# A change to a kernel

A Trainium2 kernel in Tile. Each change is traced through the code before it is run; then its result is given, and at the end why.

## The inputs

From the reference program:

~~~python
D_MODEL = 1024
BATCH = 1
SEQ = 1024
DEPTH = 1
A_HEADS = 8
A_HEAD_DIM = 64
A_QK = A_HEADS * 2 * A_HEAD_DIM
A_V = A_HEADS * 2 * A_HEAD_DIM
Q_BLOCK = 128
M_HEADS = 4
M_INNER = D_MODEL
M_HEAD_DIM = M_INNER // M_HEADS
CONV_WIDTH = 4
CHUNK = 64
NUM_BUCKETS = 32
MAX_DISTANCE = 128
D_FF = 4 * D_MODEL
N_IN = 2 * A_QK + A_V + 4 * M_INNER + 2 * M_HEADS + 2 * D_MODEL
EPS = 1e-6
kernel_name = "hybrid_diffattn_mlstm_gated_block"
_drawn_inputs = setup_inputs
def setup_inputs(seed: int = 0) -> dict:
    key = jax.random.key(seed)
    ks = jax.random.split(key, 24)
    nrm = lambda k, shape, sc: jax.random.normal(k, shape, jnp.float32) * sc
    gain = lambda k, shape: 1.0 + 0.02 * jax.random.normal(k, shape, jnp.float32)
    return {
        "x": nrm(ks[0], (BATCH, SEQ, D_MODEL), 1.0),
        "c": nrm(ks[1], (BATCH, D_MODEL), 1.0),
        "w_ada": nrm(ks[2], (DEPTH, D_MODEL, 6 * D_MODEL), 0.5 * D_MODEL ** -0.5),
        "b_ada": nrm(ks[3], (DEPTH, 6 * D_MODEL), 0.02),
        "norm_mix_g": gain(ks[4], (DEPTH, D_MODEL)),
        "norm_ffn_g": gain(ks[5], (DEPTH, D_MODEL)),
        "w_in": nrm(ks[6], (DEPTH, D_MODEL, N_IN), D_MODEL ** -0.5),
        "b_igate": nrm(ks[7], (DEPTH, M_HEADS), 0.1),
        "b_fgate": jnp.linspace(3.0, 6.0, M_HEADS, dtype=jnp.float32)[None, :] + nrm(ks[8], (DEPTH, M_HEADS), 0.1),
        "qn_g": gain(ks[9], (DEPTH, A_HEAD_DIM)),
        "kn_g": gain(ks[10], (DEPTH, A_HEAD_DIM)),
        "lam_qk": nrm(ks[11], (DEPTH, 4, A_HEAD_DIM), 0.1),
        "subln_g": gain(ks[12], (DEPTH, 2 * A_HEAD_DIM)),
        "rel_table": nrm(ks[13], (NUM_BUCKETS, A_HEADS), 0.5),
        "conv_w": nrm(ks[14], (DEPTH, CONV_WIDTH, 2 * M_INNER), CONV_WIDTH ** -0.5),
        "conv_b": nrm(ks[15], (DEPTH, 2 * M_INNER), 0.02),
        "mhn_g": gain(ks[16], (DEPTH, M_HEAD_DIM)),
        "w_a": nrm(ks[17], (DEPTH, A_V, D_MODEL), A_V ** -0.5),
        "w_m": nrm(ks[18], (DEPTH, M_INNER, D_MODEL), M_INNER ** -0.5),
        "w_out": nrm(ks[19], (DEPTH, D_MODEL, D_MODEL), D_MODEL ** -0.5),
        "w_ff1": nrm(ks[20], (DEPTH, D_MODEL, D_FF), D_MODEL ** -0.5),
        "w_ff2": nrm(ks[21], (DEPTH, D_FF, D_MODEL), D_FF ** -0.5),
    }
def setup_inputs(seed=0):
    import zlib
    import numpy as np
    out = dict(_drawn_inputs(seed))
    spreads = {}
    factors = {'norm_mix_g': 8.0,
     'norm_ffn_g': 6.206,
     'b_igate': 64.0,
     'qn_g': 8.0,
     'kn_g': 8.0,
     'lam_qk': 6.873,
     'subln_g': 32.024,
     'rel_table': 2.852,
     'conv_b': 64.0,
     'mhn_g': 34.288}
    for name, (base, spread) in spreads.items():
        noise = np.random.default_rng([zlib.crc32(name.encode()), seed]).standard_normal(out[name].shape)
        drawn = base * np.exp(spread * noise) if base else spread * noise
        out[name] = __import__('jax').numpy.asarray(drawn.astype(out[name].dtype))
    for name, factor in factors.items():
        out[name] = (out[name] * factor).astype(out[name].dtype)
    return out
~~~

## The kernel

This version passes the check below. Parts that the changes do not touch are left out, as marked.

~~~python
import math
from contextlib import ExitStack
import concourse.bass as bass
import concourse.tile as tile
from concourse import mybir
from concourse._compat import with_exitstack
F32 = mybir.dt.float32
F32R = mybir.dt.float32r
BF16 = mybir.dt.bfloat16
AF = mybir.ActivationFunctionType
ALU = mybir.AluOpType
AX = mybir.AxisListType
PSUM = bass.MemoryType.PSUM
DRAM = bass.MemoryType.DRAM
P = 128
S = 1024
D = 1024
NT = S // P
KT = D // P
AH = 8
MH = 4
DFF = 4096
# ... lines 23 to 37 left out
):
    nc = tc.nc
    x2 = x[0]
    out2 = out[0]
    cp = ctx.enter_context(tc.tile_pool(name="cp", bufs=1))
    dp = ctx.enter_context(tc.tile_pool(name="dp", bufs=1, space=DRAM))
    wp = ctx.enter_context(tc.tile_pool(name="wp", bufs=2))
    xp = ctx.enter_context(tc.tile_pool(name="xp", bufs=4))
# ... lines 46 to 48 left out
    def wt(tag, shape, name, dt=F32):
        return sp.tile(shape, dt, name=name, tag=tag, bufs=BUFS[tag])
    def bank(tag, name):
        return pp.tile([P, 512], F32, name=name, tag=tag, bufs={"mm": 2, "pa": 3, "pb": 3}[tag])
# ... lines 53 to 57 left out
    xn_d = dp.tile([S, D], F32, name="xn_d")
# ... lines 59 to 67 left out
    class Params:
        def __init__(self, name, n):
            self.n, self.r = n, 0
            self.rows = wt("u", [n, P], name + "r")
            self.cols = cp.tile([P, n], F32, name=name)
        def add(self, src, n):
            r = self.r
            pin(nc.sync.dma_start(self.rows[r:r + n, 0:src.shape[-1]], src))
            self.r += n
            return self.cols[:, r:r + n]
        def turn(self):
            tp = bank("pb", "tp")
# ... lines 80 to 90 left out
    shf = cp.tile([P, 2, KT], F32, name="shf")
    gsf = cp.tile([P, KT], F32, name="gsf")
# ... lines 93 to 97 left out
    at = cp.tile([P, 3, 2, MH], F32, name="at")
    dec = cp.tile([P, 2, MH], F32, name="dec")
    turn = [0]
    def split_lo(dst, src, hi, pool=None):
        if pool is None:
            turn[0] += 1
            pool = turn[0] % 2
        return (nc.gpsimd if pool else nc.vector).tensor_tensor(dst, src, hi.bitcast(F32), op=ALU.subtract)
    def load_w(parts, n, pool=None, factor=None):
        hi = wp.tile([P, 2048], F32R, name="w_hi", tag="wh")
        lo = wp.tile([P, 2048], F32R, name="w_lo", tag="wl")
        for q, (src, sel) in enumerate(parts):
            st = wp.tile([P, 1024], F32, name="w_st", tag="ws", bufs=2)
            m = src.shape[1]
            nc.sync.dma_start(st.rearrange("p (n c) -> p n c", n=m), src)
            sv = st.rearrange("p (n c) -> p n c", n=m)
            if factor is not None:
                nc.vector.tensor_tensor(sv, sv, factor(q), op=ALU.mult)
            hv, lv = (sel(t.rearrange("p (n c) -> p n c", n=n)) for t in (hi, lo))
            nc.scalar.activation(hv, sv, AF.Copy)
            split_lo(lv, sv, hv, pool)
        return tuple(t.rearrange("p (n c) -> p n c", n=n) for t in (hi, lo))
    def rows_of(n):
        return [(lambda v, q=q: v[:, q * n // 2:(q + 1) * n // 2, :]) for q in range(2)]
    def load_cols(w, c0, pool=None, factor=None):
        src = w[:, c0:c0 + 256].rearrange("(k p) c -> p k c", p=P)
        return load_w([(f(src), f) for f in rows_of(KT)], KT, pool, factor)
    def mm3(o, ah, al, bh, bl, first, last):
        nc.tensor.matmul(o, lhsT=ah, rhs=bh, start=first, stop=False)
        nc.tensor.matmul(o, lhsT=ah, rhs=bl, start=False, stop=False)
        nc.tensor.matmul(o, lhsT=al, rhs=bh, start=False, stop=last)
    class ActX:
        def __init__(self, name):
            self.t = [[xp.tile([P, 4, S], F32R, name=f"{name}{r}{i}", tag="x") for i in range(2)] for r in range(2)]
        def at(self, k, t0, n):
            return tuple(self.t[r][k // 4][:, k % 4, t0:t0 + n] for r in range(2))
    class ActY:
        def __init__(self, name):
            self.h = [wt("r", [P, S], f"{name}h{k}", F32R) for k in range(8)]
            self.l = [wt("v" if k < 4 else "e", [P, S], f"{name}l{k}", F32R) for k in range(8)]
        def at(self, k, t0, n):
            return self.h[k][:, t0:t0 + n], self.l[k][:, t0:t0 + n]
# ... lines 140 to 151 left out
    def proj_tok(a, w, o, j):
        for k in range(KT):
            ah, al = a.at(k, j * P, P)
            mm3(o, ah, al, w[0][:, k, :], w[1][:, k, :], k == 0, k == KT - 1)
    def proj_feat(a, w, o, c0, t0, n=512):
        for k in range(KT):
            bh, bl = a.at(k, t0, n)
            mm3(o, w[0][:, k, c0:c0 + P], w[1][:, k, c0:c0 + P], bh, bl, k == 0, k == KT - 1)
    def feat_steps(a, get_w, c0, t0, tag, out):
        box = []
        def step(q):
            if not q:
                box.append(bank(tag, "ps"))
            w = get_w()
            for k in range(q * KT // 2, (q + 1) * KT // 2):
                bh, bl = a.at(k, t0, 512)
                mm3(box[0], w[0][:, k, c0:c0 + P], w[1][:, k, c0:c0 + P], bh, bl, k == 0, k == KT - 1)
            if q == 2 - 1:
                out(box[0])
        return [lambda q=q: step(q) for q in range(2)]
    def tok_steps(a, get_w, j, tag, out):
        box = []
        def step(t, q):
            if not box:
                box.append(bank(tag, "ps"))
            w = get_w()
            for k in range(q * KT // 1, (q + 1) * KT // 1):
                ah, al = a.at(k, (j + t) * P, P)
                mm3(box[0][:, t * 256:(t + 1) * 256], ah, al, w[0][:, k, :], w[1][:, k, :], k == 0, k == KT - 1)
            if t and q == 1 - 1:
                out(box[0])
        return [lambda t=t, q=q: step(t, q) for t in range(2) for q in range(1)]
    def once(load):
        box = []
        def get():
            if not box:
                box.append(load())
            return box[0]
        return get
    def rsqrt(dst, src, n, scale):
        nc.vector.tensor_scalar(dst, src, scale, EPS, op0=ALU.mult, op1=ALU.add)
        nc.gpsimd.tensor_tensor(dst, dst, nhalf[:, 0:n], op=ALU.pow)
    def rsqrt_newton(dst, src, n, scale):
        nt = cp.tile([P, 2, 16], F32, name="nt", tag="nt", bufs=2)
        aa, tt = nt[:, 0, 0:n], nt[:, 1, 0:n]
        nc.vector.tensor_scalar(aa, src, scale, EPS, op0=ALU.mult, op1=ALU.add)
        nc.scalar.activation(dst, aa, AF.Ln)
        nc.scalar.activation(dst, dst, AF.Exp, scale=-0.5)
        nc.vector.tensor_tensor(tt, dst, dst, op=ALU.mult)
        nc.vector.scalar_tensor_tensor(tt, tt, -0.5, aa, op0=ALU.mult, op1=ALU.mult)
        nc.vector.scalar_tensor_tensor(dst, tt, 1.5, dst, op0=ALU.add, op1=ALU.mult)
    def run(steps):
        for f in steps:
            f()
    def weave(main, filler):
        done = 0
        for i, f in enumerate(main):
            f()
            want = (i + 1) * len(filler) // len(main)
            run(filler[done:want])
            done = want
# ... lines 213 to 222 left out
    xs, tps = {}, {}
    def x_square(j):
        xt = xs[j] = wt("v", [P, D], "xt")
        nc.sync.dma_start(xt, x2[j * P:(j + 1) * P, :])
        jk = wt("f", [P, D], "jk", BF16)
        pin(nc.scalar.activation(jk, xt, AF.Square, accum_out=ssx[:, j:j + 1]))
# ... lines 229 to 232 left out
    def x_turn(j):
        xt = xs.pop(j)
# ... lines 235 to 239 left out
        for q, tp in enumerate(tps.pop(j)):
# ... lines 241 to 243 left out
    def load_mod(q, j):
        wa = wt("e", [P, 2, 512], "wa")
        src = w_ada[0, j * P:(j + 1) * P, 0:2048].rearrange("p (s c) -> p s c", s=2)
# ... lines 247 to 261 left out
    def modulate(q):
# ... lines 263 to 275 left out
        def step(n):
            m, k = n // 2, n % 2 * 2
            v = xT[q][m][:, k:k + 2, :]
            for i in range(2):
                kk = q * 4 + k + i
                vi, g, b = v[:, i, :], gsc[:, kk:kk + 1], shg[:, 0, kk:kk + 1]
                if q:
                    pin(nc.vector.tensor_scalar(vi, vi, g, b, op0=ALU.mult, op1=ALU.add))
                else:
                    pin(nc.scalar.activation(vi, vi, AF.Identity, bias=b, scale=g))
            hh, hl = (hT.t[r][q][:, k:k + 2, m * 256:(m + 1) * 256] for r in range(2))
            pin(nc.scalar.activation(hh, v, AF.Copy))
            run(rest[-1:])
            rest.append(lambda: pin(split_lo(hl, v, hh, n % 2 > 0)))
            if n == 7:
                run(rest[-1:])
        return [lambda n=n: step(n) for n in range(8)]
    gb = cp.tile([P, 8], F32, name="gb")
    def first_unit(mos, wgs):
# ... lines 295 to 297 left out
        def half(q, js=range(NT)):
            ks = range(q * 4, q * 4 + 4)
            for j in js:
# ... lines 301 to 310 left out
                if j % 4 == 3:
                    for k in ks:
                        b = hT.at(k, (j // 4) * 512, 512)
                        nc.tensor.matmul(
                            gps[j // 4][0:16, :], lhsT=wgs[:, k, :], rhs=b[0], start=k == 0, stop=False,
                            skip_group_check=True,
                        )
                        nc.tensor.matmul(
                            gps[j // 4][0:8, :], lhsT=wgs[:, k, 0:8], rhs=b[1], start=False, stop=k == KT - 1,
                            skip_group_check=True,
# ... lines 321 to 327 left out
    def ml_gates(gps):
# ... lines 329 to 332 left out
        tp = bank("pa", "tp")
# ... lines 334 to 351 left out
        for q in range(2):
            tp = bank("pb", "tp")
# ... lines 354 to 369 left out
        tp = bank("pb", "tp")
# ... lines 371 to 382 left out
        cs, tot, end = ll[:, 0], ll[:, 1], ll[:, 2]
        nc.vector.tensor_tensor(cold, cold, cs, op=ALU.subtract)
# ... lines 385 to 397 left out
    def ada_unit(u):
        c0 = 2048 + u * 256
        box = []
        def gather():
            ac = cp.tile([P, 256], F32, name="ac", tag="ac", bufs=1)
            box.append(ac)
            src = w_ada[0][:, c0:c0 + 256].rearrange("(k p) c -> p k c", p=P)
            for q in range(2):
                st = wp.tile([P, 1024], F32, name="w_st", tag="ws", bufs=2)
# ... lines 407 to 416 left out
        def total():
            ac = box[0]
# ... lines 419 to 426 left out
            else:
# ... lines 428 to 431 left out
                s0 = (u - 4) * 2
# ... lines 433 to 437 left out
    def gate_unit(i):
        dst = (sga_d, sgm_d)[i // 4]
# ... lines 440 to 446 left out
            feat_steps(hT, get_w, t * P, t0, "mm", lambda ps, t=t, t0=t0: out(ps, t, t0))
            for t in range(2) for t0 in (0, 512)
        ), [])
    def ml_v(h, vts):
        w = []
        def step(jj):
            if not w:
                w.append(next_w())
            ps = bank("mm", "vps")
            for t in range(2):
                proj_tok(hT, w[0], ps[:, t * 256:(t + 1) * 256], jj * 2 + t)
            vt = wt("v", [P, 2, 2, 258], "vt", F32R)
            psv = ps.rearrange("p (t d) -> p t d", t=2)
            nc.scalar.activation(vt[:, :, 0, 0:256], psv, AF.Copy)
            nc.vector.tensor_tensor(vt[:, :, 1, 0:256], psv, vt[:, :, 0, 0:256].bitcast(F32), op=ALU.subtract)
            nc.gpsimd.memset(vt[:, :, 0, 256:258].bitcast(F32), 1.0)
            nc.gpsimd.memset(vt[:, :, 1, 256:258].bitcast(F32), 0.0)
            vts.append(vt)
# ... lines 465 to 467 left out
        return sum((tok_steps(hT, get_w, 2 * jj, "mm", lambda ps: mos.append(out_gate(ps))) for jj in range(4)), [])
    def ml_qk(h, qk, kcs):
        w = {}
        def step(i, t):
            scl = (0.5, 0.5 / 16.0)[i]
            if i not in w:
                w[i] = next_w()
            ch = i * 8 + h * 2 + t
            u = wt("u", [P, S + 3], "u")
            nc.gpsimd.memset(u[:, 0:3], 0.0)
            for t0 in (0, 512):
                ps = bank("mm", "ups")
                proj_feat(hT, w[i], ps, t * P, t0)
                nc.scalar.copy(u[:, 3 + t0:3 + t0 + 512], ps)
            ac = wt("b", [P, S], "cv")
            nc.vector.tensor_scalar(
                ac, u[:, 0:S], cvw[:, 0, ch:ch + 1], cvb[:, ch:ch + 1], op0=ALU.mult, op1=ALU.add
            )
            for j in range(1, 4):
                nc.vector.scalar_tensor_tensor(
                    ac, u[:, j:j + S], cvw[:, j, ch:ch + 1], ac, op0=ALU.mult, op1=ALU.add
                )
            sg = wt("e", [P, S], "sl")
            nc.scalar.activation(sg, ac, AF.Tanh, scale=0.5)
            nc.vector.scalar_tensor_tensor(ac, sg, 1.0, ac, op0=ALU.add, op1=ALU.mult)
            qh = wt("r", [P, S], "qk_h", F32R)
            ql = wt("r", [P, S], "qk_l", F32R)
            nc.scalar.activation(qh, ac, AF.Copy, scale=scl)
            nc.vector.scalar_tensor_tensor(ql, ac, scl, qh.bitcast(F32), op0=ALU.mult, op1=ALU.subtract)
            qk.append((qh, ql))
            if i == 1:
                kcs.append(ac)
        return [lambda i=i, t=t: step(i, t) for i in range(2) for t in range(2)]
    def ml_core(h, qk, kcs, vts, mos):
        state = {}
        def weights(g):
# ... lines 504 to 519 left out
            st = bank("pa", "st")
# ... lines 521 to 543 left out
        def keys(g):
            tp = bank("pb", "tp")
# ... lines 546 to 579 left out
        def inter(g):
            ch = state.pop(("ch", g))
            it = state["it", g] = wt("f", [P, 2, 258], "it")
            for tt in range(2):
                ts_ = slice(g * 256 + tt * P, g * 256 + (tt + 1) * P)
# ... lines 585 to 609 left out
        def finish(g):
# ... lines 611 to 615 left out
            tp = bank("pa", "tp")
# ... lines 617 to 627 left out
        def step(f, g):
            return lambda: f(g)
# ... lines 630 to 639 left out
        return steps, [step(finish, 3)]
    def at_start():
        tc.keep_in_program_order(nc.scalar.preload_act_table_set("natural_log_exp_and_others"))
        nc.vector.scalar_tensor_tensor(gsf, shf[:, 1, :], 1.0, gffn, op0=ALU.add, op1=ALU.mult)
# ... lines 644 to 647 left out
        lsum = cp.tile([P, 2], F32, name="lsum")
        nc.vector.tensor_reduce(lsum, lv[:, :, 0, :], axis=AX.X, op=ALU.add)
        nc.scalar.activation(lsum, lsum, AF.Exp)
        nc.vector.tensor_tensor(nlam, lsum[:, 1:2], lsum[:, 0:1], op=ALU.subtract)
        nc.vector.tensor_scalar(nlam, nlam, -LAM_INIT, None, op0=ALU.add)
        nc.vector.tensor_scalar(subg, subg, 1.0 - LAM_INIT, None, op0=ALU.mult)
        relt = cp.tile([32, AH], F32, name="relt")
        nc.sync.dma_start(relt, rel_table)
        hot = wt("b", [32, S], "hot")
        nc.sync.dma_start(hot, k_hot)
        ub = wt("b", [AH, S], "ub")
        for q in range(2):
            bp = bank("pb", "bp")
            nc.tensor.matmul(bp[0:AH, :], lhsT=relt, rhs=hot[:, q * 512:(q + 1) * 512], start=True, stop=True)
            nc.scalar.mul(ub[:, q * 512:(q + 1) * 512], bp[0:AH, :], 8.0)
# ... lines 663 to 665 left out
        nc.sync.dma_start(ub_d[:, P - 1:S + P - 1], ub)
    def at_qk(h, hd):
        get_w = once(next_w)
        hd["raw"] = {}
        def out(ps, hf, jj):
            if jj == 0:
                hd["raw"][hf] = wt("u", [P, 4, 256], "raw")
            nc.scalar.copy(hd["raw"][hf][:, jj * 2:jj * 2 + 2, :], ps.rearrange("p (t c) -> p t c", t=2))
        return sum((
            tok_steps(hT, get_w, hf * 4 + jj * 2, "mm", lambda ps, hf=hf, jj=jj: out(ps, hf, jj))
            for hf in range(2) for jj in range(2)
        ), [])
    def at_v(h, vts):
        w = []
        def step(jj):
            if not w:
                w.append(next_w())
            ps = bank("mm", "vps")
            for t in range(2):
                proj_tok(hT, w[0], ps[:, t * 256:(t + 1) * 256], jj * 2 + t)
            vt = wt("v", [P, 4, 2, P], "va", F32R)
            psv = ps.rearrange("p (a d) -> p a d", a=4)
            nc.scalar.activation(vt[:, :, 0, :], psv, AF.Copy)
            nc.vector.tensor_tensor(vt[:, :, 1, :], psv, vt[:, :, 0, :].bitcast(F32), op=ALU.subtract)
            vts.append(vt)
        return [lambda jj=jj: step(jj) for jj in range(4)]
    def at_prep(h, hd):
        hd["q"] = {}
        def norm(hf):
            if hf == 0:
                hd["k"] = [wt("r", [P, S], "kb", F32R) for _ in range(2)]
                bs = hd["bs"] = wt("b", [P, S], "bs")
                nc.sync.dma_start(
                    bs, bass.AP(tensor=ub_d.tensor, offset=ub_d.offset + h * (S + P), ap=[[1, P], [1, S]])
                )
            raw = hd["raw"][hf]
            sq = wt("e", [P, 4, 256], "sq")
            nc.scalar.activation(sq, raw, AF.Square)
            rr = cp.tile([P, 16], F32, name="rr", tag="rr", bufs=2)
            nc.vector.tensor_reduce(rr, sq.rearrange("p t (g d) -> p (t g) d", d=64), axis=AX.X, op=ALU.add)
            rsqrt_newton(rr, rr, 16, 1.0 / 64)
            rv = raw.rearrange("p t (g d) -> p (t g) d", d=64)
            nc.vector.tensor_tensor(rv, rv, rr.unsqueeze(2).to_broadcast([P, 16, 64]), op=ALU.mult)
        def turn_(hf, i):
            if i == 0:
                hd["q"][hf] = [wt("r", [P, 2, 512], "qe", F32R) for _ in range(2)]
            qe, kb = hd["q"][hf], hd["k"]
            ts_ = slice(hf * 512, hf * 512 + 512)
            tp = bank("pb", "tp")
            for t in range(4):
                nc.tensor.transpose(tp[:, t * P:(t + 1) * P], hd["raw"][hf][:, t, i * P:(i + 1) * P], ident)
            for e in range(2):
                pr = slice(e * 64, e * 64 + 64)
                po = slice(64 - e * 64, 128 - e * 64)
                if i == 0:
                    hi, lo = qe[e][pr, 0, :], qe[e][pr, 1, :]
                else:
                    hi, lo = kb[e][pr, ts_], kb[e][po, ts_]
                nc.scalar.activation(hi, tp[pr, :], AF.Copy, scale=qg[pr, i:i + 1])
                nc.vector.scalar_tensor_tensor(
                    lo, tp[pr, :], qg[pr, i:i + 1], hi.bitcast(F32), op0=ALU.mult, op1=ALU.subtract
# ... lines 727 to 733 left out
    def at_core(h, hd, vts):
        state = {}
        def soft(qi):
            hf, q4 = qi // 4, qi % 4
            n = (qi + 1) * P
            mneg = cp.tile([P, 4], F32, name="mneg", tag="mneg", bufs=3)
            ssum = cp.tile([P, 4], F32, name="ssum", tag="ssum", bufs=3)
            es = []
            for e in range(2):
                ee = wt("e", [P, S], "ee")
                step = 512 if n % 512 in (0, 256, 384) or n < 512 else n // 2
                for c0 in range(0, n, step):
                    w = min(step, n - c0)
                    lg = bank("pa", "lg")
                    for r in range(2):
                        nc.tensor.matmul(
                            lg[:, 0:max(256, w)], lhsT=hd["q"][hf][e][:, r, q4 * P:(q4 + 1) * P],
                            rhs=hd["k"][e][:, c0:c0 + max(256, w)], start=r == 0, stop=r == 1,
                        )
                    first = 3.0e38 if c0 == 0 else mneg[:, 2 + e:3 + e]
                    last = mneg[:, e:e + 1] if c0 + w >= n else mneg[:, 2 + e:3 + e]
                    nc.vector.tensor_tensor_reduce(
                        ee[:, c0:c0 + w], lg[:, 0:w], hd["bs"][:, n - c0 - w:n - c0][:, ::-1], -0.125, first,
                        ALU.add, ALU.min, last,
                    )
                nc.scalar.activation(
                    ee[:, 0:n], ee[:, 0:n], AF.Exp, bias=mneg[:, e:e + 1], scale=-1.0, accum_out=ssum[:, e:e + 1]
                )
                es.append(ee)
# ... lines 763 to 770 left out
        def turn_p(qi):
            pe = state[qi][0]
            state["pt", qi] = []
            for g in range((qi + 4) // 4):
                nb = min(4, qi + 1 - g * 4)
                tp = bank("pb", "tp")
                for b in range(nb):
                    kk = g * 4 + b
                    nc.tensor.transpose(tp[:, b * P:(b + 1) * P], pe[:, kk * P:(kk + 1) * P], ident)
                pth = wt("f", [P, 512], "pth", F32R)
                ptl = wt("f", [P, 512], "ptl", F32R)
                nc.scalar.activation(pth[:, 0:nb * P], tp[:, 0:nb * P], AF.Copy)
                nc.vector.tensor_tensor(
                    ptl[:, 0:nb * P], tp[:, 0:nb * P], pth[:, 0:nb * P].bitcast(F32), op=ALU.subtract
                )
                state["pt", qi].append((pth, ptl))
        def sums(qi):
            hf, q4 = qi // 4, qi % 4
            if q4 == 0:
                state["y", hf] = (wt("m", [P, 4, P], "yt"), cp.tile([P, 4], F32, name="ssy", tag="ssy", bufs=2))
            yt, ssy = state["y", hf]
            _, ssum = state.pop(qi)
            pts = state.pop(("pt", qi))
            pv = bank("pb", "pv")
# ... lines 795 to 801 left out
            nc.scalar.activation(yt[:, q4, :], pv[:, 128:256], AF.Copy, scale=ssum[:, 2:3])
# ... lines 803 to 805 left out
            nc.scalar.activation(pv[:, 256:384], yt[:, q4, :], AF.Square, accum_out=ssy[:, q4:q4 + 1])
            if q4 == 3:
                (rsqrt_newton if h < AH - 1 else rsqrt)(ssy, ssy, 4, 1.0 / P)
                nc.vector.tensor_tensor(yt, yt, ssy.unsqueeze(2).to_broadcast([P, 4, P]), op=ALU.mult)
        def finish(hf):
            yt, _ = state.pop(("y", hf))
            tp = bank("pb", "tp")
            for t in range(4):
                nc.tensor.transpose(tp[:, t * P:(t + 1) * P], yt[:, t, :], ident)
            yo = wt("m", [P, 512], "ya")
            nc.scalar.activation(yo, tp, AF.Copy, scale=subg)
            nc.gpsimd.dma_start(ya_d[h * P:(h + 1) * P, hf * 512:(hf + 1) * 512], yo)
        steps = []
        for n in range(8 + 1):
            if n < 8:
                steps.append(lambda qi=n: soft(qi))
            if 0 <= n - 1 < 8:
                steps.append(lambda qi=n - 1: turn_p(qi))
            if n >= 1:
                steps.append(lambda qi=n - 1: sums(qi))
            if n == 5:
                steps.append(lambda: finish(0))
        return steps, [lambda: finish(1)]
    def reload(a, src, pool=None):
        def step(t0, k):
            st = wp.tile([P, 2, 512], F32, name="w_st", tag="ws", bufs=2)
            nc.sync.dma_start(st, src[k * P:(k + 2) * P, t0:t0 + 512].rearrange("(k p) t -> p k t", p=P))
            for i in range(2):
                ah, al = a.at(k + i, t0, 512)
                nc.scalar.activation(ah, st[:, i, :], AF.Copy)
                split_lo(al, st[:, i, :], ah, pool)
        return [lambda t0=t0, k=k: step(t0, k) for t0 in (0, 512) for k in range(0, KT, 2)]
    def gated(src, f0, t0):
        sg = wt("f", [P, 512], "sg")
        nc.sync.dma_start(sg, src[f0:f0 + P, t0:t0 + 512])
# ... lines 841 to 845 left out
    def m_unit(ym, u):
        get_w = once(next_w)
        def part(t, t0):
            f0 = u * 256 + t * P
            box = []
            steps = feat_steps(
                ym, get_w, t * P, t0, "mm",
                lambda ps: nc.gpsimd.dma_start(mb_d[f0:f0 + P, t0:t0 + 512], box[0](ps)),
            )
            def start():
                box.append(gated(sgm_d, f0, t0))
                steps[0]()
            return [start] + steps[1:]
        return sum((part(t, t0) for t0 in (0, 512) for t in range(2)), [])
    def cols(c0, pool=None):
        plan.append(lambda: load_cols(w_in[0], c0, pool))
    def gate_cols(i):
        cols((C_GA, C_GM)[i // 4] + (i % 4) * 256, True)
    def qk_cols(h):
        srcs = [
            w_in[0][:, c0 + h * P:c0 + (h + 1) * P].rearrange("(k p) c -> p k c", p=P) for c0 in (C_AQ, C_AK)
        ]
        plan.append(lambda: load_w([(srcs[q], lambda v, q=q: v[:, :, q * P:(q + 1) * P]) for q in range(2)], KT, True))
    AT_GATES = {0: 3, 2: 4, 4: 5, 5: 6, 6: 7}
    cols(C_MO)
    for h in range(MH):
        for c0 in (C_MQ, C_MK, C_MV):
            cols(c0 + h * 256)
# ... lines 874 to 885 left out
    for u in range(4):
        plan.append(lambda u=u: load_cols(w_m[0], u * 256, True))
    ada = [ada_unit(u) for u in range(16)]
    qk, kcs, vts, mos = [], [], [], []
    for j in range(NT + 3):
        if j < NT:
            x_square(j)
        if 1 <= j <= NT:
            x_turn(j - 1)
        if j < NT:
            x_rms(j)
        if 2 <= j < NT + 2:
# ... lines 898 to 900 left out
        if j == 2:
            par = Params("par", 67)
            gmix = par.add(row(norm_mix_g), KT)
            bada = par.add(row(b_ada), 6 * KT).rearrange("p (s k) -> p s k", s=6)
            gffn = par.add(row(norm_ffn_g), KT)
# ... lines 906 to 909 left out
            wg = wt("f", [P, KT, 8], "wg")
            wgs = wt("f", [P, KT, 16], "wgs", F32R)
            pin(nc.sync.dma_start(wg, w_in[0][:, C_MG:C_MG + 8].rearrange("(k p) c -> p k c", p=P)))
            nc.scalar.activation(wgs[:, :, 0:8], wg, AF.Copy)
            nc.vector.tensor_tensor(wgs[:, :, 8:16], wg, wgs[:, :, 0:8].bitcast(F32), op=ALU.subtract)
            for i, g in enumerate((b_igate, b_fgate)):
# ... lines 916 to 919 left out
    weave(modulate(0), [lambda j=j: load_mod(1, j) for j in range(NT)])
    half, gps = first_unit(mos, wgs)
    half(0, range(5))
    later = modulate(1)
    half(0, range(5, NT))
    run(later)
    ahead()
    half(1)
# ... lines 928 to 932 left out
    qg = cp.tile([P, 2], F32, name="qg")
    for i, g in enumerate((qn_g, kn_g)):
        for hf in range(2):
            nc.sync.dma_start(qg[hf * 64:(hf + 1) * 64, i:i + 1], g.rearrange("o d -> d o"))
    late = []
    heads = [dict() for _ in range(AH)]
    for h in range(MH):
        a = ada[4 * h:4 * h + 4]
        qs, vs = ml_qk(h, qk, kcs), ml_v(h, vts)
        run(qs[0:3] + late + [a[0][0]] + qs[3:4] + vs + [a[0][1]])
# ... lines 943 to 949 left out
            o = at_qk(0, heads[0])
            n = len(o) // 2
            filler = [a[1][0]] + o[:n] + [a[1][1], a[2][0]] + o[n:] + [a[2][1], a[3][0], at_start]
        weave(core, filler)
        late = late + [a[3][1]]
    vts = []
    run(at_v(0, vts) + late + at_prep(0, heads[0]))
    late = []
    for h in range(AH):
        core, nlate = at_core(h, heads[h], vts)
        filler = list(late)
        if h + 1 < AH:
            filler += at_qk(h + 1, heads[h + 1])
            if h in AT_GATES:
                filler += gate_unit(AT_GATES[h])
            filler += at_prep(h + 1, heads[h + 1])
        else:
            ym = ActX("ym")
            units = sum((m_unit(ym, u) for u in range(4)), [])
            filler += reload(ym, ym_d, True) + units[0:12 * 2]
        weave(core, filler)
        late = nlate
        if h % 2 and h + 1 < AH:
            vts = []
            run(at_v(h + 1, vts))
    ya = ActY("ya")
    weave(late + units[12 * 2:], reload(ya, ya_d, False))
    mg = ActX("mg")
    for u in range(4):
        w = load_cols(w_a[0], u * 256, True)
        for t in range(2):
            f0 = u * 256 + t * P
            for t0 in (0, 512):
                mb = wt("m", [P, 512], "mb")
                nc.sync.dma_start(mb, mb_d[f0:f0 + P, t0:t0 + 512])
                gate = gated(sga_d, f0, t0)
                ps = bank("mm", "mps")
                proj_feat(ya, w, ps, t * P, t0)
                sg = gate(ps)
                nc.vector.tensor_tensor(sg, sg, mb, op=ALU.add)
# ... lines 990 to 1094 stand in the diff
]
_OUTS = [((1, S, D), "float32")]
def _constants():
    import numpy as np
    u = np.arange(P)
    sq = np.stack([
        np.eye(P), u[:, None] <= u[None, :], np.ones((P, P)),
    ]).astype(np.float32)
    dist = np.arange(S)
    nf = np.maximum(dist, 1).astype(np.float32)
    large = 16 + (np.log(nf / np.float32(16)) / np.float32(math.log(128 / 16)) * np.float32(16)).astype(np.int32)
    bucket = np.where(dist < 16, dist, np.minimum(large, 31))
    hot = (bucket[None, :] == np.arange(32)[:, None]).astype(np.float32)
    i = np.arange(32)[:, None] // 4
    t = np.arange(S)[None, :]
    rows = np.stack([t >= i * P, t != (i + 1) * P]).astype(np.float32)
    return {"k_sq": sq, "k_hot": hot, "k_rows": rows}
def kernel(**inputs):
    import numpy as _np
    import concourse.bacc as _bacc
    import concourse.tile as _tile
    from concourse import mybir as _mybir
    from concourse.bass_utils import run_bass_kernel_spmd as _run
    nc = _bacc.Bacc("TRN2", target_bir_lowering=False, num_devices=1)
    arrays, args = {}, []
    given = {n: _np.ascontiguousarray(inputs[n]) for n in _INS}
    for name, a in {**given, **_constants()}.items():
        arrays[f"in_{name}_dram"] = a
        args.append(nc.dram_tensor(f"in_{name}_dram", a.shape, _mybir.dt.from_np(a.dtype), kind="ExternalInput").ap())
    for i, (shape, dtype) in enumerate(_OUTS):
        dt = _mybir.dt.from_np(_np.dtype(dtype))
        args.append(nc.dram_tensor(f"out_{i}_dram", shape, dt, kind="ExternalOutput").ap())
    with _tile.TileContext(nc) as tc:
        kernel_body(tc, *args)
    r = _run(nc, [arrays], core_ids=[0])
    got = tuple(r.results[0][f"out_{i}_dram"] for i in range(len(_OUTS)))
    return got[0]
~~~

## The check

Each version is built for the chip and then run in the instruction-level simulator with its race detector on. The run must end, and the outputs must be finite and agree with the reference within bounds. A version can fail by a data race, a semaphore race, a deadlock, NaN or inf, wrong values, a read of memory that it has not written, or a refusal by the build. The simulator fills memory that was never written with NaN and refuses most reads of bytes that still belong to an earlier tile. Tile gives a tile its slot at its first write; tiles of one tag take their slots in the order in which the code first writes them, while other ready work may be reordered; a deadlock over slots is found when the kernel is built.

## Change 1, to the kernel above

~~~diff
--- before.py
+++ after.py
@@ -990,105 +990,361 @@
                 gh, gl = mg.at(u * 2 + t, t0, 512)
                 nc.scalar.activation(gh, sg, AF.Copy, scale=0.5)
                 nc.vector.scalar_tensor_tensor(gl, sg, 0.5, gh.bitcast(F32), op0=ALU.mult, op1=ALU.subtract)
-    hF = ActY("hF")
     gta = [wt("f", [P, 512], "gta") for _ in range(2)]
     for i in range(2):
         nc.sync.dma_start(gta[i], gt_d[0, :, i * 512:(i + 1) * 512])
-    def out_proj(hf, u):
+    ssq = cp.tile([P, NT, 4], F32, name="ssq")
+    ssf = cp.tile([P, NT], F32, name="ssf")
+    def x_rows(hf):
+        tags = ("v",) * 4 if hf else ("u", "u", "b", "b")
+        xr = [wt(tags[t], [P, D], "xr") for t in range(4)]
+        for t in range(4):
+            j = hf * 4 + t
+            nc.sync.dma_start(xr[t], x2[j * P:(j + 1) * P, :])
+        return xr
+    def out_w(u):
         g2 = gta[u // 2][:, (u % 2) * 256:(u % 2) * 256 + 256].unsqueeze(1).to_broadcast([P, 4, 256])
-        w = load_cols(w_out[0], u * 256, True, lambda q: g2)
+        return load_cols(w_out[0], u * 256, True, lambda q: g2)
+    def out_proj(hf, xr, w, u, n):
         cs = slice(u * 256, (u + 1) * 256)
-        for jj in range(2):
-            rows = slice((hf * 4 + jj * 2) * P, (hf * 4 + jj * 2 + 2) * P)
-            xs = wt("m", [P, 2, 256], "xs")
-            nc.sync.dma_start(xs, x2[rows, cs].rearrange("(t p) d -> p t d", p=P))
+        def step(jj):
             ps = bank("mm", "wps")
             for t in range(2):
                 proj_tok(mg, w, ps[:, t * 256:(t + 1) * 256], hf * 4 + jj * 2 + t)
-            nc.vector.tensor_tensor(xs, ps.rearrange("p (t c) -> p t c", t=2), xs, op=ALU.add)
-            nc.gpsimd.dma_start(xn_d[rows, cs].rearrange("(t p) d -> p t d", p=P), xs)
-    def norm2(hf):
-        xr = []
-        def rows(t):
-            j = hf * 4 + t
-            xt = wt("u" if t < 2 else "b", [P, D], "xf")
-            nc.sync.dma_start(xt, xn_d[j * P:(j + 1) * P, :])
-            jk = wt("f", [P, D], "jk", BF16)
-            ssf = cp.tile([P, 1], F32, name="ssf", tag="ssf", bufs=4)
-            nc.scalar.activation(jk, xt, AF.Square, accum_out=ssf)
-            rsqrt(ssf, ssf, 1, 1.0 / D)
-            nc.vector.tensor_scalar(xt, xt, ssf, None, op0=ALU.mult)
-            xr.append(xt)
+            for t in range(2):
+                xt = xr[jj * 2 + t]
+                j = hf * 4 + jj * 2 + t
+                nc.vector.tensor_tensor(xt[:, cs], ps[:, t * 256:(t + 1) * 256], xt[:, cs], op=ALU.add)
+                jk = wt("f", [P, 256], "jk", BF16)
+                nc.scalar.activation(jk, xt[:, cs], AF.Square, accum_out=ssq[:, j, u:u + 1])
+            if n == 3:
+                js = slice(hf * 4 + jj * 2, hf * 4 + jj * 2 + 2)
+                for t in range(2):
+                    nc.sync.dma_start(
+                        xn_d[(js.start + t) * P:(js.start + t + 1) * P, :], xr[jj * 2 + t]
+                    )
+                nc.vector.tensor_reduce(ssf[:, js], ssq[:, js, :], axis=AX.X, op=ALU.add)
+                rsqrt(ssf[:, js], ssf[:, js], 2, 1.0 / D)
+                for t in range(2):
+                    xt, r = xr[jj * 2 + t], ssf[:, js.start + t:js.start + t + 1]
+                    nc.vector.tensor_scalar(xt, xt, r, None, op0=ALU.mult)
+        return [lambda jj=jj: step(jj) for jj in range(2)]
+    def norm_feat(hf, xr, dst):
         def feat(k):
             tp = bank("pb", "tp")
             for t in range(4):
                 nc.tensor.transpose(tp[:, t * P:(t + 1) * P], xr[t][:, k * P:(k + 1) * P], ident)
-            hv = wt("f", [P, 512], "hv")
-            nc.vector.tensor_scalar(hv, tp, gsf[:, k:k + 1], shf[:, 0, k:k + 1], op0=ALU.mult, op1=ALU.add)
-            fh, fl = hF.at(k, hf * 512, 512)
-            nc.scalar.activation(fh, hv, AF.Copy)
-            split_lo(fl, hv, fh)
-        return [lambda t=t: rows(t) for t in range(4)], [lambda k=k: feat(k) for k in range(KT)]
-    for u in range(4):
-        out_proj(0, u)
-    rows0, feat0 = norm2(0)
-    run(rows0)
-    for u in range(2):
-        out_proj(1, u)
-    run(feat0[0:4])
-    out_proj(1, 2)
-    run(feat0[4:8])
-    out_proj(1, 3)
-    rows1, feat1 = norm2(1)
-    run(rows1)
+            nc.vector.tensor_scalar(dst(k), tp, gsf[:, k:k + 1], shf[:, 0, k:k + 1], op0=ALU.mult, op1=ALU.add)
+        return [lambda k=k: feat(k) for k in range(KT)]
+    def parts(dst, src, pool):
+        nc.scalar.activation(dst[0], src, AF.Copy)
+        split_lo(dst[1], src, dst[0], pool)
+    def sub(o, a, b, pool):
+        (nc.gpsimd if pool else nc.vector).tensor_tensor(o, a, b, op=ALU.subtract)
+    def add(o, a, b, pool):
+        (nc.gpsimd if pool else nc.vector).tensor_tensor(o, a, b, op=ALU.add)
     NG = DFF // 256
-    gtf = wt("b", [P, D], "gtf")
+    act_d = dp.tile([DFF, S], F32, name="act_d")
+    xr0 = x_rows(0)
+    ws = {}
+    for n in range(4):
+        ws[n] = out_w(n)
+        run(out_proj(0, xr0, ws[n], n, n))
+    eb = [wt("e", [P, 2, 512], f"eb{k}") for k in range(4)]
+    rb = [[wt("r", [P, 2, 512], f"rb{r}{k}", F32R) for r in range(2)] for k in range(4)]
+    e_at = lambda k: eb[k // 2][:, k % 2, :]
+    r_at = lambda k: (rb[k // 2][0][:, k % 2, :], rb[k // 2][1][:, k % 2, :])
+    feat0 = norm_feat(0, xr0, e_at)
+    def half0(k):
+        feat0[k]()
+        parts(r_at(k), e_at(k), k % 2)
+    xr1 = x_rows(1)
+    f0 = [lambda k=k: half0(k) for k in range(KT)]
+    o = []
+    for n in range(4):
+        u = 3 - n
+        def load(u=u):
+            if u < 2:
+                ws[u] = out_w(u)
+        o.append(load)
+        o += [lambda n=n, u=u, i=i: out_proj(1, xr1, ws[u], u, n)[i]() for i in range(2)]
+    run(o[0:4])
+    for i in range(8):
+        f0[i]()
+        if i % 2:
+            run(o[4 + i:6 + i])
+    wturn = [0]
+    def w_tile():
+        wturn[0] += 1
+        t = wp.tile([P, 2048], F32R, name="w_op", tag="wh" if wturn[0] % 2 else "wl")
+        return t.rearrange("p (s r k c) -> p s r k c", s=2, r=2, k=4)
+    def mm_block(ps, a, b, first):
+        for k in range(4):
+            (ah, al), (bh, bl) = a(k), b(k)
+            for r, (p, q) in enumerate(((ah, bh), (ah, bl), (al, bh))):
+                nc.tensor.matmul(
+                    ps, lhsT=p, rhs=q, start=first and k == 0 and r == 0, stop=k == 3 and r == 2,
+                    skip_group_check=True,
+                )
+    def lhs(t, s):
+        return lambda k: (t[:, s, 0, k, :], t[:, s, 1, k, :])
+    B = {}
+    B[1] = r_at
+    B[2] = lambda k: r_at(4 + k)
+    class Group:
+        def __init__(self, g):
+            self.g = g
+        def store(self, t, t0, c):
+            r0 = self.g * 256 + t * P
+            nc.sync.dma_start(act_d[r0:r0 + P, t0:t0 + 512], c)
+        def square(self, dst, c):
+            nc.vector.scalar_tensor_tensor(dst, c, 0.0, c, op0=ALU.max, op1=ALU.mult)
+        def prod(self, i, ps, first):
+            mm_block(ps, self.a[i], B[i], first)
+        def load(self, early=False):
+            g = self.g
+            self.a = {}
+            if early:
+                st = wp.tile([P, 1024], F32, name="w_st", tag="ws", bufs=2)
+                st = st.rearrange("p (k c) -> p k c", k=KT)
+                nc.sync.dma_start(st, w_ff1[0][:, g * 256:g * 256 + P].rearrange("(k p) c -> p k c", p=P))
+                t = w_tile()
+                for s in range(2):
+                    parts((t[:, s, 0], t[:, s, 1]), st[:, s * 4:s * 4 + 4, :], True)
+                    self.a[1 + s] = lhs(t, s)
+                return
+            self.st = []
+            for q in range(2):
+                if g % 2:
+                    st = wt("u", [P, 1024], "w_st")
+                else:
+                    st = wp.tile([P, 1024], F32, name="w_st", tag="ws", bufs=2)
+                st = st.rearrange("p (k c) -> p k c", k=4)
+                nc.sync.dma_start(
+                    st, w_ff1[0][q * 512:(q + 1) * 512, g * 256:(g + 1) * 256].rearrange("(k p) c -> p k c", p=P)
+                )
+                self.st.append(st)
+        def weights(self, order):
+            (a11, a21), (a12, a22) = ((st[:, :, 0:P], st[:, :, P:2 * P]) for st in self.st)
+            out = []
+            for n, i in enumerate(order):
+                if n % 2 == 0:
+                    t = w_tile()
+                s = n % 2
+                if i == 7:
+                    s3 = wt("f", [P, 4, P], "s3")
+                    sub(s3, a11, a21, True)
+                    src = s3
+                elif i == 5:
+                    add(a21, a21, a22, True)
+                    src = a21
+                elif i == 6:
+                    sub(a11, a21, a11, True)
+                    src = a11
+                elif i == 3:
+                    sub(a12, a12, a11, True)
+                    src = a12
+                else:
+                    src = {1: a11, 2: a12, 4: a22}[i]
+                parts((t[:, s, 0], t[:, s, 1]), src, LOPS[i])
+                self.a[i] = lhs(t, s)
+        def first(self):
+            pa = bank("mm", "pa1")
+            self.m1 = wt("m", [P, 512], "m1")
+            self.prod(1, pa, True)
+            nc.scalar.activation(self.m1, pa, AF.Copy)
+            self.pa = pa
+        def second(self):
+            self.prod(2, self.pa, False)
+            c = wt("f", [P, 512], "c11")
+            nc.scalar.activation(c, self.pa, AF.Relu)
+            nc.vector.tensor_tensor(c, self.pa, c, op=ALU.mult)
+            self.store(0, 0, c)
+        def p7(self):
+            self.pc = bank("pb", "pc")
+            self.m7 = wt("b", [P, 512], "m7")
+            self.prod(7, self.pc, True)
+            nc.scalar.activation(self.m7, self.pc, AF.Copy)
+        def p5(self):
+            self.pb = bank("pa", "pb5")
+            self.prod(5, self.pb, True)
+            add(self.m7, self.pb, self.m7, False)
+        def p6(self):
+            pd = bank("mm", "pd")
+            self.prod(6, pd, True)
+            add(self.m1, pd, self.m1, False)
+            add(self.m7, self.m7, self.m1, False)
+            self.square(self.m7, self.m7)
+            self.store(1, 512, self.m7)
+        def p3(self):
+            self.prod(3, self.pb, False)
+            c = wt("f", [P, 512], "c12")
+            add(c, self.pb, self.m1, False)
+            self.square(c, c)
+            self.store(0, 512, c)
+        def p4(self):
+            self.prod(4, self.pc, False)
+            add(self.m1, self.pc, self.m1, False)
+            self.square(self.m1, self.m1)
+            self.store(1, 0, self.m1)
+    LOPS = {1: True, 2: True, 3: True, 4: True, 5: True, 6: True, 7: True}
+    PRE = 4
+    groups = [Group(g) for g in range(NG)]
+    for g in groups[0:2]:
+        g.load(True)
+    raw = xp.tile([P, 2, 4, 512], F32, name="raw", tag="x")
+    b_at = lambda k: raw[:, k // 4, k % 4, :]
+    feat1 = norm_feat(1, xr1, b_at)
+    for g in groups[0:2]:
+        g.first()
+    for g in groups[2:PRE]:
+        g.load(True)
+    for g in groups[0:2]:
+        g.second()
+    run(feat1[0:2])
+    for g in groups[2:PRE]:
+        g.first()
+    run(feat1[2:5])
+    for g in groups[2:PRE]:
+        g.second()
+    run(feat1[5:8])
+    T = {}
+    for i in (7, 5, 6, 4):
+        t = xp.tile([P, 2, 4, 512], F32R, name=f"t{i}", tag="x")
+        T[i] = t
+        B[i] = lambda k, t=t: (t[:, 0, k, :], t[:, 1, k, :])
+        if i == 6:
+            vb = [wt("v", [P, 2, 512], "vb", F32R) for _ in range(4)]
+            B[3] = lambda k: (vb[k][:, 0, :], vb[k][:, 1, :])
+        for k in range(4):
+            b11, b21, b12, b22 = e_at(k), e_at(4 + k), b_at(k), b_at(4 + k)
+            if i == 7:
+                src = wt("f", [P, 512], "t3")
+                sub(src, b22, b12, False)
+            elif i == 5:
+                src = b12
+                sub(b12, b12, b11, False)
+            elif i == 6:
+                parts(B[3](k), b22, True)
+                src = b22
+                sub(b22, b22, b12, False)
+            else:
+                src = b21
+                sub(b21, b21, b22, False)
+            parts(B[i](k), src, k % 2)
+    for n, g in enumerate(groups):
+        g_early = n < PRE
+        a_keep = g.a if g_early else None
+        g.load()
+        if g_early:
+            g.a = a_keep
+            g.weights((7, 5, 6, 3, 4))
+            for f in (g.p7, g.p5, g.p6, g.p3, g.p4):
+                f()
+        else:
+            g.weights((1, 7, 2, 5, 6, 3, 4))
+            for f in (g.first, g.p7, g.second, g.p5, g.p6, g.p3, g.p4):
+                f()
+    NC = DFF // 1024
+    order = (1, 7, 2, 4, 5, 6, 3)
+    acc = []
+    for n in range(3):
+        acc.append(xp.tile([P, 2, 4, 512], F32, name=f"acc{n}", tag="x"))
+    au, aa, av, ab, ac = (acc[n // 2][:, n % 2] for n in range(5))
+    for q, t0, c0 in ((aa, 0, 0), (ab, 0, 512), (ac, 512, 0), (av, 512, 512)):
+        nc.sync.dma_start(q, xn_d[t0:t0 + 512, c0:c0 + 512].rearrange("(t p) c -> p t c", p=P))
+    xs2 = xp.tile([P, 4, 2, 512], F32R, name="s_op", tag="x")
+    sets = {}
+    ub = [wt(t, [P, 2, 512], "s_op", F32R) for t in ("u", "u", "b", "b")]
+    sets["s", 0] = lambda k: (ub[k][:, 0, :], ub[k][:, 1, :])
+    sets["s", 1] = lambda k: (xs2[:, k, 0, :], xs2[:, k, 1, :])
+    for n in range(2):
+        tt = [wp.tile([P, 2048], F32R, name="t_op", tag=t).rearrange("p (k r c) -> p k r c", k=2, r=2) for t in ("wh", "wl")]
+        sets["t", n] = lambda k, tt=tt: (tt[k // 2][:, k % 2, 0, :], tt[k // 2][:, k % 2, 1, :])
+    cnt = [0]
+    def pool():
+        cnt[0] += 1
+        return cnt[0] % 2 > 0
+    st = {}
+    def fetch(c):
+        for half in range(2):
+            for k in range(4):
+                r0 = c * 1024 + half * 512 + k * P
+                w = wt("v" if half else "e", [P, D], "w2")
+                nc.sync.dma_start(w, w_ff2[0][r0:r0 + P, :])
+                (nc.gpsimd if pool() else nc.vector).tensor_tensor(w, w, gtf, op=ALU.mult)
+                a = wt("r", [P, S], "act")
+                nc.sync.dma_start(a, act_d[r0:r0 + P, :])
+                st[c, half, k] = (a, w)
+    def prep(c, n):
+        i = order[n % 7]
+        s, t = sets["s", n % 2], sets["t", n % 2]
+        for k in range(4):
+            (a1, w1), (a2, w2) = st[c, 0, k], st[c, 1, k]
+            a11, a21, a12, a22 = a1[:, 0:512], a1[:, 512:1024], a2[:, 0:512], a2[:, 512:1024]
+            b11, b12, b21, b22 = w1[:, 0:512], w1[:, 512:1024], w2[:, 0:512], w2[:, 512:1024]
+            if i == 1:
+                l, r = a11, b11
+            elif i == 7:
+                l, r = wt("m", [P, 512], "s3"), wt("f", [P, 512], "t3")
+                sub(l, a11, a21, pool())
+                sub(r, b22, b12, pool())
+            elif i == 2:
+                l, r = a12, b21
+            elif i == 4:
+                l, r = a22, b21
+                sub(b12, b12, b11, pool())
+                sub(b11, b22, b12, pool())
+                sub(b21, b21, b11, pool())
+            elif i == 5:
+                l, r = a21, b12
+                add(a21, a21, a22, pool())
+            elif i == 6:
+                l, r = a11, b11
+                sub(a11, a21, a11, pool())
+            else:
+                l, r = a12, b22
+                sub(a12, a12, a11, pool())
+            parts(s(k), l, pool())
+            parts(t(k), r, pool())
+    banks = {}
+    def product(c, n):
+        i = order[n % 7]
+        s, t = sets["s", n % 2], sets["t", n % 2]
+        if i in (1, 5):
+            banks["p"] = [bank(b, "p2") for b in ("mm", "mm", "pa", "pa")]
+        elif i in (7, 6):
+            banks["q"] = [bank(b, "q2") for b in ("pb", "pb", "pb", "pa")]
+        bs = banks["p" if i in (1, 2, 5, 3) else "q"]
+        d = {1: au, 7: av, 2: aa, 4: ac, 5: av, 6: au, 3: ab}[i]
+        last = c == NC - 1
+        for j in range(4):
+            ps = bs[j]
+            mm_block(ps, lambda k, j=j: tuple(v[:, j * P:(j + 1) * P] for v in s(k)), t, i in (1, 5, 7, 6))
+            if i == 1 and c == 0:
+                nc.scalar.activation(au[:, j], ps, AF.Copy)
+            elif i != 6 or not last:
+                add(d[:, j], ps, d[:, j], False)
+            if last and i in (4, 5):
+                for q in {4: (ac,), 5: (av, ab)}[i]:
+                    add(q[:, j], q[:, j], au[:, j], True)
+            if last and i == 6:
+                for q in (ac, av, ab):
+                    add(q[:, j], ps, q[:, j], False)
+            if last:
+                for q, t0, c0 in {2: ((aa, 0, 0),), 6: ((ac, 4, 0), (av, 4, 512)), 3: ((ab, 0, 512),)}.get(i, ()):
+                    nc.sync.dma_start(out2[(t0 + j) * P:(t0 + j + 1) * P, c0:c0 + 512], q[:, j])
+    gtf = wp.tile([P, 1024], F32, name="gtf", tag="ws", bufs=2)
     nc.sync.dma_start(gtf, gt_d[1])
-    acc = []
-    for j in range(NT):
-        if j % 4 == 0:
-            acc4 = xp.tile([P, 4, D], F32, name=f"acc{j}", tag="x")
-        acc.append(acc4[:, j % 4, :])
-        nc.sync.dma_start(acc[j], xn_d[j * P:(j + 1) * P, :])
-    def ff1(g):
-        w = load_cols(w_ff1[0], g * 256, True)
-        a4 = xp.tile([P, 4, S], F32R, name="act", tag="x")
-        a = [[a4[:, 2 * t + i, :] for i in range(2)] for t in range(2)]
-        def step(t, t0):
-            ts_ = slice(t0, t0 + 512)
-            ps = bank("mm", "fps")
-            proj_feat(hF, w, ps, t * P, t0)
-            sq = wt("f", [P, 512], "sqr")
-            nc.scalar.activation(sq, ps, AF.Relu)
-            nc.vector.tensor_tensor(sq, ps, sq, op=ALU.mult)
-            ah, al = a[t][0][:, ts_], a[t][1][:, ts_]
-            nc.scalar.activation(ah, sq, AF.Copy)
-            split_lo(al, sq, ah, True)
-        return a, [lambda t=t, t0=t0: step(t, t0) for t0 in (0, 512) for t in range(2)]
-    def ff2(g, a):
-        src = w_ff2[0][g * 256:(g + 1) * 256, :].rearrange("(k p) c -> p k c", p=P)
-        w = load_w([(f(src), f) for f in rows_of(2)], 2, True, lambda q: gtf.unsqueeze(1))
-        for j in range(NT):
-            js = slice(j * P, (j + 1) * P)
-            for c0 in (0, 512):
-                cs = slice(c0, c0 + 512)
-                ps = bank("pa" if c0 else "pb", "o2")
-                for k in range(2):
-                    mm3(ps, a[k][0][:, js], a[k][1][:, js], w[0][:, k, cs], w[1][:, k, cs], k == 0, k == 1)
-                nc.vector.tensor_tensor(acc[j][:, cs], ps, acc[j][:, cs], op=ALU.add)
-                if g == NG - 1:
-                    nc.sync.dma_start(out2[js, cs], acc[j][:, cs])
-    a0, s0 = ff1(0)
-    a1, s1 = ff1(1)
-    weave(s0[0:2] + s1[0:2], feat1)
-    run(s0[2:4] + s1[2:4])
-    pend = [a0, a1]
-    for g in range(2, NG + 2):
-        ff2(g - 2, pend.pop(0))
-        if g < NG:
-            a, st = ff1(g)
-            run(st)
-            pend.append(a)
+    fetch(0)
+    prep(0, 0)
+    for n in range(7 * NC):
+        c = n // 7
+        if n + 1 < 7 * NC:
+            prep((n + 1) // 7, n + 1)
+        if n % 7 == 5 and c + 1 < NC:
+            fetch(c + 1)
+        product(c, n)
 _INS = [
     "x", "c", "w_ada", "b_ada", "norm_mix_g", "norm_ffn_g", "w_in", "b_igate", "b_fgate", "qn_g", "kn_g",
     "lam_qk", "subln_g", "rel_table", "conv_w", "conv_b", "mhn_g", "w_a", "w_m", "w_out", "w_ff1", "w_ff2",
~~~

### Trace

1. The hunks, in diff order.
 - `hF = ActY("hF")` goes; `ssq` [P, 8, 4] and `ssf` [P, 8] come into `cp`, each under its own tag.
 - `x_rows` loads residual rows into four 4 KiB tiles (tags u, u, b, b, or four of v).
 - `out_w` and `out_proj` split the weight load from the matmul. The sum is added in place into `xr`, per-chunk squares go to `ssq[:, j, u]`, and on `n == 3` the rows go to `xn_d` and are normalised.
 - `norm_feat`, `parts`, `sub` and `add` are helpers.
 - A driver runs half 0, then mixes half 1's list `o` with `f0`.
 - `Group` does ff1 as a seven-product block scheme, storing to `act_d`; tags wh, wl, ws, u, f, m, b and banks mm, pa, pb.
 - T operands use `xp` tag x (`raw`, `t7`, `t5`, `t6`, `t4`) and v.
 - ff2 uses the same scheme by 1024-row chunks: three `acc` tiles and `xs2` in x, operands in u, b, wh, wl, e, v, r, and eight banks.

2. Half 0: `for n in range(4): ws[n] = out_w(n); run(out_proj(0, xr0, ws[n], n, n))`. Every n runs jj 0 and 1, so `ssq[:, 0:4, 0:4]` is written in full. At n = 3, jj = 0, `js = slice(0, 2)` reduces `ssq[:, 0:2, :]`: four columns, all written by n = 0..3. Half 0 closes.

3. Weights kept for half 1: wh and wl have two slots each. After half 0, `ws[2]` and `ws[3]` are the newest. Half 1 takes u = 3, 2 from them and loads u = 1, 0 again, as `if u < 2` says. The slots taken by the reload belong to weights that are already used. This closes.

4. Building `o`: per n, one `load` and two steps, so 12 entries: 0 load, 1-2 steps of n=0 (u=3); 3 load, 4-5 steps of n=1 (u=2); 6 load, 7-8 steps of n=2 (u=1); 9 load, 10-11 steps of n=3 (u=0).

5. Running `o`: `run(o[0:4])` runs entries 0, 1, 2, 3. Then `if i % 2: run(o[4 + i:6 + i])` for i in 0..7. At i = 1 the slice is `o[5:7]`, entries 5, 6. At i = 3 it is 7, 8. At i = 5 it is 9, 10. At i = 7 it is `o[11:13]`, entry 11 alone. Does anything run entry 4? The first slice stops before 4, the next begins at 5, and no later line names `o`. Entry 4 never runs.

6. What entry 4 is: `out_proj(1, xr1, ws[2], 2, 1)[0]`, jj = 0, so j = 4 and 5, u = 2. Its work is the residual add on columns 512:768 of `xr1[0]` and `xr1[1]`, and `accum_out=ssq[:, j, u:u + 1]` for `ssq[:, 4:6, 2]`.

7. Who else writes `ssq[:, 4:6, 2]`? The only writer of `ssq` is the activation in `out_proj`. Half 0 covers j 0..3. Entry 5 covers j 6, 7 at u = 2. Entries 1, 7 and 10 cover j 4, 5 at u = 3, 1, 0. No memset of `ssq` is printed where it is created. Those bytes are written by nobody.

8. Reader: entry 10 has n = 3, jj = 0, so `js = slice(4, 6)` and `nc.vector.tensor_reduce(ssf[:, js], ssq[:, js, :], axis=AX.X, op=ALU.add)`. It reads four columns per row, of which column 2 is unwritten. `ssq` has a tag of its own in `cp` with bufs=1, so no earlier tile of its tag lay there. The simulator's fill there is NaN. If the read is not stopped, `rsqrt` and `nc.vector.tensor_scalar(xt, xt, r, ...)` spread NaN over token rows 512..767, then through `norm_feat`. The residual is also incomplete in `xn_d`. This is certain on every schedule.

9. Can the build fail sooner? Tag x: `mg` holds four tiles to the end of `out_proj`; then `raw`, `t7`, `t5`, `t6` fill four slots and `t4` needs a fifth. `raw` is last read by `sub(b21, b21, b22, False)` for k = 0..3 at i = 4. Those subs need no byte of `t4`, so they can be scheduled ahead of the waiting `parts(B[4](0), ...)`, after which `raw` is free. No cycle here.

10. Banks: `first` on two groups holds both mm banks, and their `second` steps end them before groups 2 and 3 ask for any. In ff2, `"p"` takes 2 mm + 2 pa and `"q"` 3 pb + 1 pa, which are the 2, 3, 3 of `bank`. The order 1, 7, 2, 4, 5, 6, 3 ends each set before it is reopened. Each bank takes one accumulation group at a time with the start flag on its first matmul, as the Trainium skill's PSUM page asks. Closes.

11. Tag m: four `m1` tiles live from the early groups to their `p4`, and BUFS is among the lines left out. `ActY` shows r, v and e hold 8, 4 and 4. The depth of m cannot be read, so no fault is claimed.

12. Algebra of ff1: S3 = a11-a21, S1 = a21+a22, S2 = S1-a11, S4 = a12-S2; T3 = b22-b12, T1 = b12-b11, T2 = b22-T1, and b21-T2. With M4 signed that way, C21 = M1+M6+M7+M4, C22 = M1+M6+M7+M5, C12 = M1+M6+M5+M3. `p5`, `p6`, `p3` and `p4` match. B3 copies b22 before it is overwritten. Correct.

13. ff2: i = 4 forms T1, T2 and b21-T2 in place before 5 and 6 use b12 and b11; S1, S2, S4 follow in order, and b22 stays whole for 3. `fetch(c + 1)` comes after the prep of product 3, the last reader of the old rows. Correct.

14. Operand legality: `add` and `sub` with a PSUM operand all pass False, so VectorE; the GpSimd ones are SBUF only, as the Trainium skill's PSUM page requires. Each takes one PSUM input. Closes.

15. Weighing: the skipped entry 4 is certain, and the first instruction to meet it is the `tensor_reduce` over `ssq[:, 4:6, :]`, which reads two never-written columns. NaN onward is the same fault seen later, and the missing residual ranks behind it. The uncertain rival is the unseen depth of tag m. The forecast is a failure by a read of unwritten memory, with a report as NaN the nearest alternative.

Verdict before the run: it reads memory that it has not written, or goes out of bounds (chance of passing: 3 in 100).

### Result

The version read memory that it had not written, or went out of bounds.

~~~text
RuntimeError: Attempt to read data for sbuf tensor ssq_14022 (id: 1360) accessed memory that's partially uninitialized
~~~

## Trying a fix

Steps 5 to 8 found this fault: the skipped entry 4 is the only writer of `ssq[:, 4:6, 2]`, which fits "partially uninitialized" for `ssq_14022`. Shifting the later slices back by one makes them start where `run(o[0:4])` stops and covers entries 4 to 11.

~~~diff
--- before.py
+++ after.py
@@ -1073,5 +1073,5 @@
         f0[i]()
         if i % 2:
-            run(o[4 + i:6 + i])
+            run(o[3 + i:5 + i])
     wturn = [0]
     def w_tile():
~~~

The slices become 4:6, 6:8, 8:10 and 10:12, so all twelve entries run once and in order, and both `n == 3` reductions find four written columns. `ws[2]` is used by entries 4 and 5 before entry 6 reloads weights. No tile is added. What remains is what the stopped run hid: a race or a numerical bound in the seven-product feed-forward, whose algebra closes on a recount. Chance of passing: 81 in 100.

The patched version passed the check.

The run bears out the cause: with only `run(o[3 + i:5 + i])` changed, the read passes, and no second fault shows behind it within the check's bounds; the patched version was not run on a chip. The patch cures the fault. The try's "No tile is added" holds only for tags and slots: entry 4, once it runs, takes one more `mm` bank tile and two more `jk` tiles. The patch gives up nothing of the change, since the interleaving of `o` with `f0` stays and only the slice positions move by one. Extending the first slice to `run(o[0:5])` would also cover every entry.

## Why change 1 failed

The deciding rule is the code's own list arithmetic: consecutive slices must meet with no gap. Before the change, `norm2` squared each whole row with a single `accum_out=ssf`, so no partial column could be missing. A chip would be harmed too (not run): the sum would take stale bytes, and rows 512 to 767, columns 512 to 767 of `xn_d` would lack the attention and mLSTM projection whatever those bytes held.

The trace in hindsight. Step 5 decided it, by listing the slices index by index. Recounted, steps 6 and 7 hold.

Step 11 rested on left-out lines, the depth of tag m; `ActY` shows only that r, v and e hold at least 8, 4 and 4. Step 9 rested on the scheduler moving the later subs ahead of the waiting `parts`. The patched version keeps both pieces of code, so its pass settles for the build and simulator that neither one deadlocks. It likewise supports the algebra of steps 12 and 13 within the check's bounds.

To carry over. When a change interleaves a list of deferred steps with other work by slices, write out every index each slice runs and confirm that each entry runs exactly once, above all one that alone writes part of a buffer reduced later.
